# A change to a kernel

A Trainium2 kernel in Tile for eight cores. Each change is traced through the code before it is run; then its result is given, and at the end why.

## The inputs

From the reference program:

~~~python
D_MODEL = 1024
BATCH = 1
SEQ = 1024
DEPTH = 2
GRID_W = 64
CTX_LEN = 256
D_MIX = D_MODEL
HEAD_DIM = 64
A_WIDTH = D_MIX // 2
A_HEADS = A_WIDTH // HEAD_DIM
A_KV_HEADS = A_HEADS // 4
A_GROUP = A_HEADS // A_KV_HEADS
B_WIDTH = D_MIX // 4
B_GROUPS = B_WIDTH // HEAD_DIM
CHUNK = 128
C_WIDTH = D_MIX // 4
C_HEADS = C_WIDTH // HEAD_DIM
C_QK_DIM = HEAD_DIM // 2
D_FF = 256 * ((8 * D_MODEL // 3 + 255) // 256)
CONV_W = 3
Q_BLOCK = 128
ROPE_THETA = 10000.0
EPS = 1e-6
N_MOD = 6
IN_SIZES = (A_WIDTH, A_KV_HEADS * HEAD_DIM, A_KV_HEADS * HEAD_DIM,
            B_WIDTH, B_WIDTH,
            C_WIDTH, C_WIDTH, C_WIDTH)
IN_SPLITS = tuple(int(s) for s in np.cumsum(IN_SIZES)[:-1])
D_IN = int(sum(IN_SIZES))
kernel_name = "hybrid_headgroup_dit_block"
_drawn_inputs = setup_float32
def setup_float32(seed: int = 0) -> dict:
    key = jax.random.key(0)
    ks = jax.random.split(key, 26)
    nrm = lambda k, shp: jax.random.normal(k, shp, jnp.float32)
    L, D = DEPTH, D_MODEL
    return {
        "x": nrm(ks[0], (BATCH, SEQ, D)),
        "c": nrm(ks[1], (BATCH, D)),
        "ctx": nrm(ks[2], (BATCH, CTX_LEN, D)),
        "c_ctx": nrm(ks[3], (D,)),
        "w_mod": nrm(ks[4], (L, D, N_MOD * D)) * (0.5 * D ** -0.5),
        "b_mod": nrm(ks[5], (L, N_MOD * D)) * 0.01,
        "g_pre_mix": 1.0 + 0.02 * nrm(ks[6], (L, D)),
        "g_post_mix": 1.0 + 0.02 * nrm(ks[7], (L, D)),
        "w_in": nrm(ks[8], (L, D, D_IN)) * D ** -0.5,
        "gq_a": 1.0 + 0.02 * nrm(ks[9], (L, HEAD_DIM)),
        "gk_a": 1.0 + 0.02 * nrm(ks[10], (L, HEAD_DIM)),
        "gv_b": 1.0 + 0.02 * nrm(ks[11], (L, B_WIDTH)),
        "w_s": nrm(ks[12], (L, B_GROUPS, CHUNK, CHUNK)) * CHUNK ** -0.5,
        "b_s": nrm(ks[13], (L, B_GROUPS, CHUNK)) * 0.02,
        "lam_q1": nrm(ks[14], (L, C_QK_DIM)) * 0.1,
        "lam_k1": nrm(ks[15], (L, C_QK_DIM)) * 0.1,
        "lam_q2": nrm(ks[16], (L, C_QK_DIM)) * 0.1,
        "lam_k2": nrm(ks[17], (L, C_QK_DIM)) * 0.1,
        "g_sub_c": 1.0 + 0.02 * nrm(ks[18], (L, HEAD_DIM)),
        "w_out": nrm(ks[19], (L, D_MIX, D)) * D_MIX ** -0.5,
        "g_pre_ffn": 1.0 + 0.02 * nrm(ks[20], (L, D)),
        "g_post_ffn": 1.0 + 0.02 * nrm(ks[21], (L, D)),
        "w_up": nrm(ks[22], (L, D, 2 * D_FF)) * D ** -0.5,
        "w_conv": nrm(ks[23], (L, CONV_W, 2 * D_FF)) * CONV_W ** -0.5,
        "b_conv": nrm(ks[24], (L, 2 * D_FF)) * 0.02,
        "w_down": nrm(ks[25], (L, D_FF, D)) * D_FF ** -0.5,
    }
def setup_float32(seed=0):
    import zlib
    import numpy as np
    out = dict(_drawn_inputs(seed))
    spreads = {}
    factors = {'g_pre_mix': 6.336,
     'g_post_mix': 6.464,
     'gq_a': 8.0,
     'gk_a': 8.0,
     'gv_b': 8.0,
     'b_s': 8.0,
     'lam_q1': 8.0,
     'lam_k1': 6.3,
     'lam_q2': 5.409,
     'lam_k2': 3.505,
     'g_sub_c': 55.915,
     'g_pre_ffn': 5.271,
     'g_post_ffn': 7.007,
     'b_conv': 5.467}
    for name, (base, spread) in spreads.items():
        noise = np.random.default_rng([zlib.crc32(name.encode()), seed]).standard_normal(out[name].shape)
        drawn = base * np.exp(spread * noise) if base else spread * noise
        out[name] = __import__('jax').numpy.asarray(drawn.astype(out[name].dtype))
    for name, factor in factors.items():
        out[name] = (out[name] * factor).astype(out[name].dtype)
    return out
def setup_inputs():
    return {k: jnp.asarray(v).astype(jnp.bfloat16) for k, v in setup_float32(0).items()}
~~~

## The kernel

This version passes the check below. Parts that the changes do not touch are left out, as marked.

~~~python
import numpy as np
import ml_dtypes
import concourse.bass as bass
from concourse import mybir
F32 = mybir.dt.float32
BF = mybir.dt.bfloat16
H16 = mybir.dt.float16
AF = mybir.ActivationFunctionType
ALU = mybir.AluOpType
AX = mybir.AxisListType
L = 2
D = 1024
KT = 8
NX = 128
NC = 32
C0 = 130
NT = 162
NFF = 22
EPS = 1e-6
ALL8 = [list(range(8))]
# ... lines 21 to 67 left out
def _body(tc, nc, ins, outs, es, math):
# ... lines 69 to 73 left out
    wk = es.enter_context(tc.sbuf_pool(name="wk", bufs=2))
    def wtile():
        return wpool.tile([128, 4096], BF, name="wt")
# ... lines 77 to 80 left out
    def A(*args, **kw):
        i = nc.scalar.activation(*args, **kw)
        if args[2] not in (AF.Copy, AF.Square, AF.Identity):
            if fence[0] is not None:
                order(i, fence[0])
            fence[1].append(i)
        return i
    def act_set(name):
        if fence[2] == name:
            return
        i = nc.scalar.preload_act_table_set(name)
        for s in fence[1]:
            order(i, s)
        if fence[0] is not None:
            order(i, fence[0])
        fence[:] = [i, [], name]
    strict = [False, None]
    def mm(*args, **kw):
        i = nc.tensor.matmul(*args, **kw)
        if strict[0]:
            if strict[1] is not None:
                order(i, strict[1])
            strict[1] = i
        return i
# ... lines 105 to 116 left out
    LNEXP, GELU, SILU = "natural_log_exp_and_others", "gelu_apprx_tanh_and_others", "silu_and_others"
# ... lines 118 to 131 left out
    held = {}
# ... lines 133 to 136 left out
    def release(name, trigger):
        for i in held.pop(name, []):
            tc.add_manual_dep(i.ins, getattr(trigger, "ins", trigger).name,
                              mybir.DependencyInfo(mybir.DependencyClass.Sync, mybir.DependencyReason.DATA), reason="after the exchange")
# ... lines 141 to 176 left out
    def load_win(l):
        W[l]["in"] = [None] * 4
        for b in (1, 0, 3, 2):
            hold = None if l > 0 else ("mod" if b != 2 else "k0")
            wv = wtile()[:].rearrange("p (k f) -> p k f", k=8)
            ld(hold, out=wv, in_=ins["w_in"][l][:, b * 512:b * 512 + 512].rearrange("(k p) f -> p k f", p=128))
            W[l]["in"][b] = wv
            if l == 0 and b == 1:
                ld("mod", out=rope[:].rearrange("p a b -> p (a b)"),
                   in_=rtab[bass.ds(pid, 1), :, :].rearrange("o p f -> (o p) f"))
    def load_rest(l):
        W[l]["out"] = []
        for b in range(2):
            wv = (act.tile([128, 4096], BF, name="gt16") if b else wk.tile([128, 4096], BF, name="xa", bufs=1))[:].rearrange("p (k f) -> p k f", k=8)
            ld("kc%d" % l, out=wv, in_=ins["w_out"][l][:, b * 512:b * 512 + 512].rearrange("(k p) f -> p k f", p=128))
            W[l]["out"].append(wv)
        W[l]["up"] = []
        W[l]["dn"] = []
        for gi in range(11):
            wv = wtile()[:].rearrange("p (k s f) -> p k s f", k=8, s=2)
            for s in range(2):
                c = s * 2816 + gi * 256
                ld("kc%d" % l, out=wv[:, :, s, :], in_=ins["w_up"][l][:, c:c + 256].rearrange("(k p) f -> p k f", p=128))
            W[l]["up"].append(wv)
            if gi % 2 == 1 or gi == 10:
                b = gi // 2
                nk = 4 if b < 5 else 2
                w2v = wtile()[:, 0:nk * 1024].rearrange("p (k f) -> p k f", k=nk)
                ld("kc%d" % l, out=w2v, in_=ins["w_down"][l][b * 512:b * 512 + nk * 128, :].rearrange("(k p) f -> p k f", p=128))
                W[l]["dn"].append(w2v)
# ... lines 207 to 217 left out
    def gather(dst, src, pattern="R p f -> S p R f", **kw):
        with tc.collective(replica_groups=ALL8, shared_outs=[dst], sems=1) as cc:
            (recv,) = cc.sems
            cc.remote_dma_broadcast_einops(dst, src, remote_sem=recv, repeat=pattern, **kw)
            cc.wait_inc(recv, 16, acquire=[dst])
            return cc.last_trigger
    def psum(stack, name, bufs):
        return stack.enter_context(tc.psum_pool(name=name, bufs=bufs, reuse_waits="tile"))
    import contextlib
    st = contextlib.ExitStack()
    pM = psum(es, "pM", 2)
    pS = psum(es, "pS", 1)
    pp = psum(st, "pp", 5)
    def one(shape=None, dt=F32):
        return pp.tile(shape or [128, 512], dt, name="one")
    hT = act.tile([128, KT, NT], H16, name="hT")
    hL = act.tile([128, KT, NT], H16, name="hL")
    yT = act.tile([128, KT, NT], H16, name="yT")
    ksa = act.tile([128, 160], H16, name="ksa")
    ksc = act.tile([128, 2, 2, 160], H16, name="ksc")
    vsrc = act.tile([128, 390], H16, name="vsrc")
    vcs = act.tile([32, 390], H16, name="vcs")
    MS = 64.0
    kala = act.tile([128, 8, 2, 160], H16, name="kala")
    kalc = act.tile([128, 8, 8, 160], H16, name="kalc")
# ... lines 243 to 245 left out
    qc = act.tile([128, 8, NT], H16, name="qc")
# ... lines 247 to 272 left out
    msw = float(np.full(2, MS, np.float16).view(np.float32)[0])
    def fill(ap, v, after=None):
        i = nc.gpsimd.memset(ap.bitcast(F32), v)
        if after is not None:
            order(i, after)
# ... lines 278 to 283 left out
    def small(shape=None, dt=F32):
        return pS.tile(shape or [128, 512], dt, name="ms")
    def cols(dst, src, w, act=False):
        ps = one([128, 1024], BF)
# ... lines 288 to 294 left out
    cT = act.tile([128, KT, 128], F32, name="vall")
    sq0 = wk.tile([128, KT, NT], BF, name="sq", bufs=1)
    sq0c = act.tile([128, KT, 128], BF, name="c_tok")
    for src in (x_tok, c_tok):
        ps = one([128, 8, 128], BF)
        for k in range(KT):
            tr(ps[:, k, :], src[:, 128 * k:128 * k + 128], ident)
        if src is x_tok:
            nc.vector.tensor_copy(xT[:, :, 0:NX], ps[:])
            A(sq0[:, :, 0:NX], ps[:], AF.Square)
        else:
            nc.vector.tensor_copy(xT[:, :, C0:NT], ps[:, :, bass.ds(quarter * 32, 32)])
            A(sq0[:, :, NX:NT], xT[:, :, NX:NT], AF.Square)
# ... lines 308 to 311 left out
    nc.vector.tensor_reduce(mod0[:].rearrange("p a b -> p (a b)"), ms0[:].rearrange("p r f -> p f r"), axis=AX.X, op=ALU.add)
# ... lines 313 to 325 left out
    def late_mod_steps(ps):
        for i in range(80):
            mm(ps[:, 4 * i:4 * i + 4], wm[1 + i // 32][:, 128 * (i % 32):128 * (i % 32) + 128], scv, start=True, stop=True)
            yield
    def late_mod(ps):
        nc.vector.tensor_reduce(mp1[:].rearrange("p (i v) -> p i v", v=2), ps[:, 0:320].rearrange("p (i u v) -> p i v u", u=2, v=2), axis=AX.X, op=ALU.add)
        ms1 = wk.tile([128, 8, 160], F32, name="lt", bufs=1)
        gather(ms1[:], mp1[:])
        return ms1
    def late_mod2(ms1):
        order(nc.vector.tensor_reduce(mod1[:].rearrange("p a b -> p (a b)"), ms1[:].rearrange("p r f -> p f r"), axis=AX.X, op=ALU.add), lastm[0])
        nc.vector.tensor_tensor(mod1[:], mod1[:], vbm[:, 16:96].unsqueeze(2).broadcast_to([128, 80, 2]), op=ALU.add)
        make_gains(0, [1, 2, 3])
        make_gains(1, [0, 1, 2, 3])
    def bcol(v, k0, k1, i, w):
        return v[:, k0:k1, i:i + 1].broadcast_to([128, k1 - k0, w])
    def rstd_of(ps_ap, shape, name):
        r = wk.tile(shape, F32, name=name, bufs=1)
        rv = r[:]
        A(rv, ps_ap, AF.Ln, bias=epst[:])
        A(rv, rv, AF.Exp, scale=-0.5)
        return r
    def colsum(sq, n):
        ps = one()
        for k in range(KT):
            mm(ps[:, 0:n], ones_k, sq[:, k, 0:n], start=(k == 0), stop=(k == KT - 1))
# ... lines 352 to 355 left out
    lastp, lastm, lastc = [None], [None], [None]
    def prestat(src, n, sq=None, name="rs"):
        if sq is None:
            sq = wk.tile([128, KT, NT], BF, name="sq", bufs=1)
            p = None
            for e, k0, k1 in EP:
                i = A(sq[:, k0:k1, 0:n], src[:, k0:k1, 0:n], AF.Square)
# ... lines 363 to 366 left out
    def prenorm(src, n, segs, G, B, dst, sq=None, r=None, pool=False, after=None):
        f = wk.tile([128, KT, NT], F32, name="xa" if pool else "lt", bufs=1)
        if r is None:
            r = prestat(src, n, sq)
        for k0, k1 in HV:
            for a0, a1, v in segs:
                o = (nc.gpsimd if pool else nc.vector).tensor_tensor(f[:, k0:k1, a0:a1], src[:, k0:k1, a0:a1], bcol(G, k0, k1, v, a1 - a0), op=ALU.mult)
                if after is not None:
                    order(o, after)
        for e, k0, k1 in ((nc.gpsimd, 0, 8),) if pool else EP:
# ... lines 377 to 379 left out
            for a0, a1, v in segs:
                lastp[0] = e.tensor_tensor(dst(k0, k1, a0, a1), f[:, k0:k1, a0:a1], bcol(B, k0, k1, v, a1 - a0), op=ALU.add)
        return f
    def lowpart(f, segs, B, hi, lo):
        t = f
        for e, k0, k1 in EV:
            e.tensor_tensor(t[:, k0:k1], f[:, k0:k1], hi[:, k0:k1], op=ALU.subtract)
            for a0, a1, v in segs:
                e.tensor_tensor(lo[:, k0:k1, a0:a1], t[:, k0:k1, a0:a1], bcol(B, k0, k1, v, a1 - a0), op=ALU.add)
    def postnorm(acc, n, segs, G, dst=None):
        sq = wk.tile([128, KT, NT], BF, name="sq", bufs=1)
        f = wk.tile([128, KT, NT], F32, name="xa", bufs=1)
        for b in range(3):
            w = min(3, 8 - 3 * b)
            ab = acc[b][:, 0:w, 0:n]
            A(sq[:, 3 * b:3 * b + w, 0:n], ab, AF.Square)
        r = rstd_of(colsum(sq, n)[:, 0:n], [128, n], "rs")
        for b in range(3):
            w = min(3, 8 - 3 * b)
            for a0, a1, v in segs:
                nc.vector.tensor_tensor(f[:, 3 * b:3 * b + w, a0:a1], acc[b][:, 0:w, a0:a1], bcol(G, 3 * b, 3 * b + w, v, a1 - a0), op=ALU.mult)
        p = None
        for e, k0, k1 in EP:
# ... lines 403 to 405 left out
            p = e.tensor_tensor((dst or xT)[:, k0:k1, 0:n], xT[:, k0:k1, 0:n], f[:, k0:k1, 0:n], op=ALU.add)
    def view3(t):
        return t[:, 0:3 * NT].rearrange("p (a n) -> p a n", a=3)
    SX, SXC = [(0, NX, 0)], [(0, C0, 0), (C0, NT, 1)]
    rtb = cst.tile([128, 4, NT], F32, name="rtb")
    wsT = cst.tile([128, L, 4, 128], BF, name="wsT")
    wsTc = cst.tile([128, 4, 32], BF, name="wsTc")
# ... lines 413 to 417 left out
    g64 = cst.tile([64, 4], BF, name="g64")
    vg = cst.tile([128, 2, 4], F32, name="vg")
    ps = one([128, 1024], BF)
    tr(ps[0:64, 0:4], gqk[:], ident[0:4, 0:4])
    nc.vector.tensor_copy(g64[:], ps[0:64, 0:4])
    ps = one()
    for i in range(2):
        mm(ps[:, 4 * i:4 * i + 4], consts[0:64, 4 + i, :], g64[:], start=True, stop=True)
    nc.vector.tensor_copy(vg[:], ps[:, 0:8].rearrange("p (a b) -> p a b", a=2))
    def make_rtb(l, i):
        for j in range(2):
            o = nc.gpsimd.tensor_scalar(rtb[:, 2 * i + j], rope[:, j], vg[:, j, 2 * i + l:2 * i + l + 1], None, op0=ALU.mult)
            order(o, lastp[0] if l == 0 else lastc[0])
    def late_prep():
# ... lines 432 to 434 left out
        for l in range(L):
            ps = one([128, 8, 128], BF)
            for g in range(4):
                tr(ps[:, g, :], ws_raw[:, 4 * l + g, :], ident)
            A(wsT[:, l], ps[:, 0:4, :], AF.Copy)
        ps = one()
        for i in range(4):
            mm(ps[:, 128 * i:128 * i + 128], consts[0:8, 7 + i, :], bs8[:], start=True, stop=True)
        A(bsb[:].rearrange("p l a q -> p (l a q)"), ps[:], AF.Copy)
        nc.vector.tensor_copy(wsTc[:], wsT[:, 0, :, bass.ds(quarter * 32, 32)])
        nc.vector.tensor_copy(bsbc[:], bsb[:, 0, :, bass.ds(quarter * 32, 32)])
    for l in range(L):
        last = l == L - 1
        win = W[l]["in"]
        wcol = lambda k, c, n: win[c // 512][:, k, c % 512:c % 512 + n]
        nq_ = NX if last else NT
# ... lines 451 to 453 left out
        act_set(LNEXP)
        B0 = modv(l, 0)
        f = prenorm(xT, NT, SXC, gvec[:, l, 0], B0, lambda k0, k1, a0, a1: hT[:, k0:k1, a0:a1], sq=sq0 if l == 0 else None)
        if l == 0:
            make_rtb(0, 1)
            make_rtb(0, 0)
            A(cT[:], psc[:], AF.Copy)
            for k0, k1 in HV:
                A(sq0c[:, k0:k1], cT[:, k0:k1], AF.Square)
        if l > 0:
            nc.gpsimd.memset(qa[64:65], 0.0)
            nc.gpsimd.memset(qc[96:97], 0.0)
        gu = act.tile([128, 2, NT], F32, name="gu")
        def proj(cols_, n, srcs, mid=None):
            pv = view3(one())
            for i, cc_ in enumerate(cols_):
                for si, src in enumerate(srcs):
                    for k in range(KT):
                        mm(pv[:, i, 0:n], cc_(k), src[:, k, 0:n], start=(i == 0 and si == 0 and k == 0),
                           stop=(si == len(srcs) - 1 and k == KT - 1), skip_group_check=True)
# ... lines 474 to 476 left out
        def rope_a1(pv, m, n):
            b16 = wk.tile([128, 2, NT], H16, name="rb")
            sq = wk.tile([128, 2, NT], BF, name="hsq")
            A(b16[:, 0:m, 0:n], pv, AF.Copy)
            A(sq[:, 0:m, 0:n], pv, AF.Square)
            return b16, sq
        def rope_a2(pv, b16, sq, m, n, cs, sn, dsts):
            pr = view3(one())[:, 0:m, 0:n]
            mm(pr, permA, b16[:, 0:m, 0:n], start=True, stop=True)
            pm = view3(one())[:, 0:m, 0:n]
            mm(pm, blk64, sq[:, 0:m, 0:n], start=True, stop=True)
            r = wk.tile([128, 2, NT], F32, name="hr")[:, 0:m, 0:n]
            A(r, pm, AF.Ln, bias=epst[:])
            A(r, r, AF.Exp, scale=-0.5)
            t1 = wk.tile([128, 2, NT], F32, name="t1")[:, 0:m, 0:n]
            t2 = wk.tile([128, 2, NT], F32, name="t2")[:, 0:m, 0:n]
# ... lines 493 to 495 left out
            for p0, p1, a0, a1, d in dsts:
                nc.vector.tensor_tensor(d, t1[p0:p1, :, a0:a1], r[p0:p1, :, a0:a1], op=ALU.mult)
        def rope_c1(pv, n):
            f32 = wk.tile([128, 2, NT], F32, name="qn", bufs=1)[:, :, 0:n]
            A(f32, pv, AF.Copy)
            return f32
        def rope_c2(pv, f32, n, dsts):
            pr = view3(one())[:, 0:2, 0:n]
            mm(pr, permC32[:], f32, start=True, stop=True)
            t1 = wk.tile([128, 2, NT], F32, name="t1")[:, :, 0:n]
            t2 = wk.tile([128, 2, NT], F32, name="t2")[:, :, 0:n]
            nc.vector.tensor_tensor(t1, pv, rope[:, 2, 0:n].unsqueeze(1).broadcast_to([128, 2, n]), op=ALU.mult)
            nc.vector.tensor_tensor(t2, pr, rope[:, 3, 0:n].unsqueeze(1).broadcast_to([128, 2, n]), op=ALU.mult)
            nc.gpsimd.tensor_tensor(t1, t1, t2, op=ALU.add)
            for a0, a1, hi, lo in dsts:
                A(hi, t1[:, :, a0:a1], AF.Copy)
                lastc[0] = nc.gpsimd.tensor_tensor(lo, t1[:, :, a0:a1], hi, op=ALU.subtract)
        def tcol(c):
            return lambda k: wcol(k, c, 128)
        AHEAD = 2
        XK = [("x", r) for r in range(8)]
        CK = [("c", j) for j in range(2)]
        def kstat(kind, h, kt):
            if kind == "a":
                return kala[:, kt[1], h, 0:128] if kt[0] == "x" else kcca[:, h, kt[1], :]
            return kalc[:, kt[1], h, 0:128] if kt[0] == "x" else kccc[:, h, kt[1], :]
        def vmov(kt, h):
            t = vall[:, kt[1]] if kt[0] == "x" else vcall[:, kt[1]]
            return t[:, 65 * h:65 * h + 65]
        def maxima(*args):
            for _ in max_steps(*args):
                pass
        def max_steps(kind, gi, nq, off, withx, na=2, bank=None, defer=None):
            chunks = [(0, 3), (3, 6), (6, 8)]
            qt, kt_, row = (qa, kala, 64) if kind == "a" else (qc, kalc, 96)
# ... lines 531 to 537 stand in the diff
                    hk = gi if kind == "a" else hq
                    mm(dst, qt[:, hq, off:off + nq], kt_[:, ch[0]:ch[1], hk, :], start=True, stop=True)
                def direct():
                    for i in range(nd):
                        for ci, ch in enumerate(chunks):
                            n = (ch[1] - ch[0]) * 160
                            b = pM.tile([128, 512], F32, name="mt")
                            score(b[:, 0:n], i, ch)
                            lastm[0] = nc.vector.tensor_reduce(mx[:, i, ci:ci + 1], b[:, 0:n], axis=AX.X, op=ALU.max)
                            yield
                def copied():
                    for i in range(na):
                        for ci, ch in enumerate(chunks):
                            n = (ch[1] - ch[0]) * 160
                            b = bank()
# ... lines 553 to 559 stand in the diff
                            next(g_)
# ... lines 561 to 571 stand in the diff
                for i in range(4):
                    hq = 4 * gi + i if kind == "a" else 2 * i + gi
                    hk = gi if kind == "a" else hq
                    mm(b[32 * i:32 * i + 32, 0:256], qt[:, hq, off:off + nq], kt_[:, :, hk, 128:160], start=True, stop=True,
                       tile_position=(0, 32 * i), skip_group_check=True)
                yield
                nm = wk.tile([128, 4], BF, name="nm")
                nc.vector.tensor_reduce(nm[:, 0:1], b[:, 0:256], axis=AX.X, op=ALU.max, negate=True)
                mcols = [nm[:, 0:1]]
            def finish():
                b = pS.tile([128, 512], F32, name="ms")
                for i, mc in enumerate(mcols):
                    mm(b[:, 128 * i:128 * i + 128], mc.broadcast_to([128, 128]), ident, start=True, stop=True)
                bv = b[:, 0:4 * nq].rearrange("p (h q) -> p h q", h=4)
                dst = qa[:, 4 * gi:4 * gi + 4, off:off + nq] if kind == "a" else qc[:, :, off:off + nq].rearrange("p (g j) q -> p j g q", j=2)[:, gi]
                turn(A(dst[row:row + 1], bv[row:row + 1], AF.Copy, scale=1.0 / MS))
            if defer is None:
                finish()
            else:
                defer(finish)
        def scores(job, t0):
            kind, gi, nq, off, kts = job[0:5]
            b = pE.tile([128, 2, 512], F32, name="et")
            bv = b[:, :, 0:4 * nq].rearrange("p t (h q) -> p t h q", h=4)
            for t in range(2):
                if kind == "a":
                    mm(bv[:, t], kstat("a", gi, kts[t0 + t]), qa[:, 4 * gi:4 * gi + 4, off:off + nq], start=True, stop=True)
                else:
                    for g in range(4):
                        mm(bv[:, t, g], kstat("c", 2 * g + gi, kts[t0 + t]), qc[:, 2 * g + gi, off:off + nq], start=True, stop=True)
            return bv
        def expo(job, bv):
            nq = job[2]
            pt = wk.tile([128, 2, 4, nq], BF, name="pt%d" % nq, bufs=3)
            turn(A(pt[:], bv, AF.Exp, scale=0.125 if job[0] == "a" else 32.0 ** -0.5))
            return pt
        def values(job, acc, t0, pt):
            kind, gi, nq, off, kts = job[0:5]
            av = acc[0:nq, 0:260].rearrange("p (h e) -> p h e", e=65)
            for t in range(2):
                for i in range(4):
                    kt = kts[t0 + t]
                    mm(av[:, i, :], pt[:, t, i, :], vmov(kt, gi if kind == "a" else 2 + 2 * gi + i // 2),
                       start=(t0 == 0 and t == 0 and i == 0), stop=(t0 + t == len(kts) - 1), skip_group_check=True)
        def normalise(job, acc, end, defer):
            kind, gi, nq, off, kts = job[0:5]
# ... lines 618 to 620 left out
            else:
                accs = wk.tile([128, 260], F32, name="accs")
                turn(A(accs[0:nq], acc[0:nq, 0:260], AF.Copy))
            av = accs[0:nq, 0:260].rearrange("p (h e) -> p h e", e=65)
            if kind == "a":
                rl = wk.tile([128, 4], F32, name="rl")
                y = wk.tile([128, 4, 64], H16, name="yA")
                nc.vector.reciprocal(rl[0:nq], av[:, :, 64])
                e.tensor_tensor(y[0:nq], av[:, :, 0:64], rl[0:nq].unsqueeze(2).broadcast_to([nq, 4, 64]), op=ALU.mult)
                nt_, ydst = 2, yT[:, 2 * gi:2 * gi + 2, off:off + nq]
            else:
                rc = wk.tile([128, 2, 2], F32, name="rc")
                o = wk.tile([128, 2, 64], F32, name="oc")
                o2 = wk.tile([128, 2, 64], F32, name="oc2")
# ... lines 635 to 640 left out
                ss = wk.tile([128, 2], F32, name="ss2")
                for h in range(2):
                    A(o2[0:nq, h], o[0:nq, h], AF.Square, accum_out=ss[0:nq, h:h + 1])
                e.tensor_tensor(o[0:nq], o[0:nq], gs[0:nq, l].unsqueeze(1).broadcast_to([nq, 2, 64]), op=ALU.mult)
                A(ss[0:nq], ss[0:nq], AF.Ln, scale=1.0 / 64, bias=epst[0:nq])
                A(ss[0:nq], ss[0:nq], AF.Exp, scale=-0.5)
                y = wk.tile([128, 2, 64], H16, name="yC")
                e.tensor_tensor(y[0:nq], o[0:nq], ss[0:nq].unsqueeze(2).broadcast_to([nq, 2, 64]), op=ALU.mult)
                nt_, ydst = 1, yT[:, 6 + gi:7 + gi, off:off + nq]
# ... lines 650 to 653 left out
                    ps = pS.tile([128, 8, 128], H16, name="ms")
# ... lines 655 to 659 left out
            else:
                defer(finish)
        jA = (NX, 0, True)
        strict[:] = [True, None]
        ka = proj([tcol(512)], NT, (hT,))
        ka1 = rope_a1(ka, 1, NT)
        if not last:
            rc_ = prestat(cT, 128, sq0c, "rsc")
        def ka_end():
            rope_a2(ka, *ka1, 1, NT, rtb[:, 2], rtb[:, 3],
                    [(0, 128, 0, NX, ksa[:, 0:128].unsqueeze(1)), (0, 128, C0, NT, ksa[:, 128:160].unsqueeze(1))])
            trig = gather(kala[0:64], ksa[:], "R (v p) t -> S p R v t", sizes=dict(v=2))
            release("k%d" % l, trig)
            return trig
        def qa_end(half, pv, b16, sq):
            qh = qa[0:64, 4 * half:4 * half + 4, 0:nq_].rearrange("p (i v) q -> p v i q", v=2)
            rope_a2(pv, b16, sq, 2, nq_, rtb[:, 0], rtb[:, 1], [(0, 64, 0, nq_, qh[:, 0]), (64, 128, 0, nq_, qh[:, 1])])
        ktrig = ka_end()
        q0 = proj([tcol(0), tcol(128)], nq_, (hT,))
        q01 = rope_a1(q0, 2, nq_)
        lowpart(f, SXC, B0, hT, hL)
        if not last:
            hc = act.tile([128, KT, 128], H16, name="ws_raw")
            prenorm(cT, 128, [(0, 128, 1)], gvec[:, l, 0], B0, lambda k0, k1, a0, a1: hc[:, k0:k1, a0:a1], r=rc_, pool=True, after=ktrig)
        q1 = proj([tcol(256), tcol(384)], nq_, (hT,), lambda: qa_end(0, q0, *q01))
        q11 = rope_a1(q1, 2, nq_)
        if l == 0:
            late_prep()
        kcd = kalc[:].rearrange("p r (g j) t -> p r g (j t)", j=2)
# ... lines 689 to 729 stand in the diff
                mm(qcp[:, i, 0:nq_], wcol(k, 1280 + 128 * i, 128), (hT, hL)[si][:, k, 0:nq_], start=(j == 0), stop=(j % 16 == 15), skip_group_check=True)
# ... lines 731 to 786 stand in the diff
        st.close()
        def gate_rest(defer):
            for n_, ((gv, ssq), (src, n, off, wmov, bias)) in enumerate(zip(gvs, gates)):
                A(ssq[:], ssq[:], AF.Ln, scale=1.0 / 256, bias=epst[:])
                A(ssq[:], ssq[:], AF.Exp, scale=-0.5)
                vn = wk.tile([128, 256], H16, name="vn")
                nc.vector.scalar_tensor_tensor(vn[:], gv[:], ssq[:], gvb[:, l], op0=ALU.mult, op1=ALU.mult)
                def finish(vn=vn, n=n, off=off, wmov=wmov, bias=bias):
                    mx_ = small()
                    mxv = mx_[:, 0:2 * n].rearrange("p (a n) -> p a n", a=2)
                    for g in range(4):
                        o = (g % 2) * 64
                        mm(mxv[o:o + 64, g // 2, :], vn[:, 64 * g:64 * g + 64], wmov[:, g, :], start=True, stop=True)
                    tt = wk.tile([128, 2, n], F32, name="gt%d" % n, bufs=1)
                    nc.vector.tensor_tensor(tt[:], mxv, bias, op=ALU.add)
                    nc.gpsimd.tensor_tensor(yT[:, 4:6, off:off + n], tt[:], gu[:, :, off:off + n], op=ALU.mult)
                defer(3 + 2 * n_, finish)
        def lambdas():
            lp = wk.tile([128, 2, L, 32], F32, name="lp", bufs=1)
            order(nc.gpsimd.tensor_tensor(lp[:, 0], lamv[:, 0], lamv[:, 1], op=ALU.mult), lastc[0])
            nc.gpsimd.tensor_tensor(lp[:, 1], lamv[:, 2], lamv[:, 3], op=ALU.mult)
            lsum = cst.tile([128, 2, L], F32, name="lsum")
            order(nc.vector.tensor_reduce(lsum[:], lp[:], axis=AX.X, op=ALU.add), lastm[0])
            A(lsum[:], lsum[:], AF.Exp)
            for ll in range(L):
                li = 0.8 - 0.6 * math.exp(-0.3 * ll)
                nc.vector.scalar_tensor_tensor(neglam[:, ll:ll + 1], lsum[:, 1, ll:ll + 1], -li, lsum[:, 0, ll:ll + 1],
                                               op0=ALU.add, op1=ALU.subtract)
                nc.gpsimd.tensor_scalar(gs[:, ll], gsb[:, ll], 1.0 - li, None, op0=ALU.mult)
        st = contextlib.ExitStack()
        pE = psum(st, "pE%d" % l, 2)
        pA = psum(st, "pA%d" % l, 1)
        X = lambda k, g: (k, g, NX, 0, tuple(XK + CK), True)
        Cx = lambda k, g: (k, g, NC, C0, tuple(CK), False)
        a0, a1, c0, c1 = X("a", 0), X("a", 1), X("c", 0), X("c", 1)
        if last:
            jobs, mjobs = [a0, a1, c0, c1], [c0, c1]
# ... lines 824 to 838 stand in the diff
        def m_stream():
            for m in mjobs:
# ... lines 841 to 852 stand in the diff
            j, t0, pt = waiting.pop(0)
            if t0 == 0:
                accs_of[j] = pA.tile([128, 512], F32, name="ac")
            values(j, accs_of[j], t0, pt)
            if t0 + 2 >= len(j[4]):
                normalise(j, accs_of.pop(j), j is jobs[-1], lambda what: defer(3 if j[0] == "a" else 6, what))
        for j in jobs:
            for t0 in range(0, len(j[4]), 2):
                if t0 == 0:
                    while j not in mdone:
# ... lines 863 to 881 stand in the diff
        strict[0] = False
        st.close()
        st = contextlib.ExitStack()
        pp = psum(st, "pc%d" % l, 1)
        pz = psum(st, "pz%d" % l, 4)
        banks3 = lambda: [pM.tile([128, 512], F32, name="mt"), pM.tile([128, 512], F32, name="mt"), small()]
        n = NX if last else NT
        segs = SX if last else SXC
        wo = W[l]["out"]
        acc3 = banks3()
        accv3 = [view3(a) for a in acc3]
        if True:
            for i, k in enumerate((4, 5, 0, 1, 2, 3, 6, 7)):
                for m in range(8):
                    mm(accv3[m // 3][:, m % 3, 0:n], wo[m // 4][:, k, 128 * (m % 4):128 * (m % 4) + 128], yT[:, k, 0:n],
                       start=(i == 0 and m % 3 == 0), stop=(i == 7), skip_group_check=True)
        postnorm(accv3, n, segs, gvec[:, l, 2])
        H = 2 if last else 4
        nh = n + 2
        h2 = act.tile([128, KT, NT + 2], H16, name="x_tok")
        prenorm(xT, n, segs, gvec[:, l, 1], modv(l, 3),
                lambda k0, k1, a0, a1: h2[:, k0:k1, a0 + 1:a1 + 1])
        act_set(SILU)
        hs = act.tile([128, KT, H], H16, name="hs%d" % l)
        hal = act.tile([128, 10, KT * H], H16, name="hal%d" % l)
        nc.gpsimd.memset(hal[:, 0], 0.0)
        nc.gpsimd.memset(hal[:, 9], 0.0)
        for i, c_ in enumerate((1, 128, 131, 162)[:H]):
# ... lines 910 to 912 left out
        for i, c_ in enumerate((129, 0, 163, 130)[:H]):
            slot = pid + 2 if i % 2 == 0 else pid
            nc.vector.tensor_copy(h2[:, :, c_:c_ + 1], hv[:, bass.ds(slot, 1), :, i:i + 1].rearrange("p o k h -> p (o k) h"))
        gT = act.tile([128, NFF, NT], H16, name="gt16")
        acc3 = banks3()
        accv3 = [view3(a) for a in acc3]
        def down(i, ms=range(8)):
            wd = W[l]["dn"][i // 4]
            for m in ms:
                mm(accv3[m // 3][:, m % 3, 0:n], wd[:, i % 4, 128 * m:128 * m + 128], gT[:, i, 0:n],
                                 start=(i == 0 and m % 3 == 0), stop=(i == NFF - 1), skip_group_check=True)
        LAG = 3
        done = 0
        for ft in range(NFF):
            b = pz.tile([128, 2, NT + 2], F32, name="zt")
            wu = W[l]["up"][ft // 2]
            for s in range(2):
                for k in range(KT):
                    mm(b[:, s, 0:nh], wu[:, k, s, (ft % 2) * 128:(ft % 2) * 128 + 128], h2[:, k, 0:nh],
                                     start=(s == 0 and k == 0), stop=(k == KT - 1), skip_group_check=True)
            ys = []
            for s in range(2):
                z = b[:, s, 0:nh]
                ci = 44 * l + 22 * s + ft
                wv_ = lambda j: vwc[:].rearrange("p a b -> p (a b)")[:, 132 * l + 44 * j + 22 * s + ft:132 * l + 44 * j + 22 * s + ft + 1]
                y = wk.tile([128, NT], F32, name=("t1", "hr")[s])
                A(y[:, 0:n], z[:, 1:1 + n], AF.Identity, bias=vbc[:, ci:ci + 1], scale=wv_(1))
                nc.vector.scalar_tensor_tensor(y[:, 0:n], z[:, 0:n], wv_(0), y[:, 0:n], op0=ALU.mult, op1=ALU.add)
                y2 = wk.tile([128, NT], F32 if s == 0 else H16, name=("t2", "hsq")[s])
                nc.vector.scalar_tensor_tensor(y2[:, 0:n], z[:, 2:2 + n], wv_(2), y[:, 0:n], op0=ALU.mult, op1=ALU.add)
                ys.append(y2)
            sg = wk.tile([128, NT], H16, name="rb")
            A(sg[:, 0:n], ys[0][:, 0:n], AF.Silu)
# ... lines 946 to 954 left out
        act_set(LNEXP)
        xo = None if not last else act.tile([128, KT, 128], BF, name="c_tok")
        postnorm(accv3, n, segs, gvec[:, l, 3], xo)
        if not last:
            st.close()
    ot = act.tile([128, D], BF, name="x_tok")
    ps = one([128, 8, 128], BF)
# ... lines 962 to 966 left out
    oalls = [wtile()[:].rearrange("p (r f) -> p r f", r=8) for _ in range(2)]
    with tc.collective(replica_groups=ALL8, shared_outs=oalls, sems=2) as cc:
        for i in range(2):
            cc.remote_dma_broadcast_einops(oalls[i], ot[:, 512 * i:512 * i + 512], remote_sem=cc.sems[i], repeat="R p f -> S p R f")
        for i in range(2):
            cc.wait_inc(cc.sems[i], 16, acquire=[oalls[i]])
# ... lines 973 to 975 left out
~~~

## The check

Each version is built for the chip and then run in the instruction-level simulator with its race detector on. The run must end, and the outputs must be finite and agree with the reference within bounds. A version can fail by a data race, a semaphore race, a deadlock, NaN or inf, wrong values, a read of memory that it has not written, or a refusal by the build. The simulator fills memory that was never written with NaN and refuses most reads of bytes that still belong to an earlier tile. Tile gives a tile its slot at its first write; tiles of one tag take their slots in the order in which the code first writes them, while other ready work may be reordered; a deadlock over slots is found when the kernel is built. The race detector takes semaphore waits and drains, with what follows from them, as order. Queue order serves between TensorE's matmuls and transposes, except in the row-tile case below; on another engine it does not order a compute instruction's write after an earlier compute instruction's read, whatever the distance. It also counts as data races, when nothing orders them, two engines on one PSUM bank and 32-partition quadrant, reads included; two matmuls from different row tiles of one tiling mode into one bank and quadrant; and two Pool instructions in which different Q7 cores both read or both write the same 16 partitions, the cores being counted from each operand's start partition. A wait on an engine's compute instruction covers its earlier compute instructions. Most reads of SBUF or PSUM bytes last written under another tensor's name are refused, padding included.

## Change 1, to the kernel above

~~~diff
--- before.py
+++ after.py
@@ -531,7 +531,8 @@
             if withx:
                 nd = 4 - na
                 mx = wk.tile([128, nd, 3], F32, name="mx%d" % nd)
-                mc_ = wk.tile([128, 2, 1280], BF, name="mc", bufs=1)[:, 0:na]
+                if na:
+                    mc_ = wk.tile([128, 2, 1280], BF, name="mc", bufs=1)[:, 0:na]
                 nm = wk.tile([128, 4], BF, name="nm")
                 def score(dst, i, ch):
                     hq = 4 * gi + i if kind == "a" else 2 * i + gi
@@ -553,7 +554,7 @@
                             score(b[:, 0:n], nd + i, ch)
                             turn(A(mc_[:, i, 160 * ch[0]:160 * ch[1]], b[:, 0:n], AF.Copy))
                             yield
-                gens = [direct(), copied()] if nd else [copied()]
+                gens = [direct(), copied()] if na else [direct()]
                 while gens:
                     for g_ in list(gens):
                         try:
@@ -561,11 +562,11 @@
                             yield
                         except StopIteration:
                             gens.remove(g_)
-                for w in (640, 320, 160):
+                for w in (640, 320, 160) if na else ():
                     nc.vector.tensor_tensor(mc_[:, :, 0:w], mc_[:, :, 0:w], mc_[:, :, w:2 * w], op=ALU.max)
-                if nd:
-                    nc.vector.tensor_reduce(nm[:, 0:nd], mx[:], axis=AX.X, op=ALU.max, negate=True)
-                lastm[0] = nc.vector.tensor_reduce(nm[:, nd:4], mc_[:, :, 0:160], axis=AX.X, op=ALU.max, negate=True)
+                lastm[0] = nc.vector.tensor_reduce(nm[:, 0:nd], mx[:], axis=AX.X, op=ALU.max, negate=True)
+                if na:
+                    lastm[0] = nc.vector.tensor_reduce(nm[:, nd:4], mc_[:, :, 0:160], axis=AX.X, op=ALU.max, negate=True)
                 mcols = [nm[:, i:i + 1] for i in range(4)]
             else:
                 b = pM.tile([128, 512], F32, name="mt")
@@ -689,41 +690,65 @@
         qhl = wk.tile([128, 2, 2, NT], H16, name="qhl", bufs=1)
         gates = [(hT, 128, 0, wsT[:, l], bsb[:, l])] + ([] if last else [(hc, 32, C0, wsTc[:], bsbc[:])])
         ups = {}
-        kc = view3(one())
-        for j in range(32):
-            i, si, k = j // 16, j // 8 % 2, j % 8
-            mm(kc[:, i, 0:NT], wcol(k, 1536 + 128 * i, 128), (hT, hL)[si][:, k, 0:NT], start=(j == 0), stop=(j % 16 == 15), skip_group_check=True)
-            if j == 7:
-                qa_end(1, q1, *q11)
-        kc = kc[:, 0:2, 0:NT]
-        kc1 = rope_c1(kc, NT)
-        for (a0, n, dst) in ((0, 128, vsrc), (C0, 32, vcs)):
-            ps = one()
-            for (c, w, o) in ((640, 128, 0), (1792, 256, 128)):
-                for k in range(KT):
-                    mm(ps[0:n, o:o + w], hT[:, k, a0:a0 + n], wcol(k, c, w), start=(k == 0), stop=(k == KT - 1))
-            if n == 128:
-                rope_c2(kc, kc1, NT, [(0, NX, ksc[:, 0, :, 0:128], ksc[:, 1, :, 0:128]), (C0, NT, ksc[:, 0, :, 128:160], ksc[:, 1, :, 128:160])])
-            A(dst[:].rearrange("p (h e) -> p h e", e=65)[:, :, 0:64],
-              ps[0:n, 0:384].rearrange("p (h e) -> p h e", e=64), AF.Copy)
         vall = act.tile([128, 8, 390], H16, name="vall")
         vcall = act.tile([128, 2, 390], H16, name="vcall")
-        load_rest(l)
-        if not last:
-            load_win(l + 1)
-        with tc.collective(replica_groups=ALL8, shared_outs=[vall[:], vcall[:], kalc[0:96]], sems=3) as cc:
-            s1, s2, s3 = cc.sems
-            cc.remote_dma_broadcast_einops(vall[:], vsrc[:], remote_sem=s1, repeat="R p f -> S p R f")
-            for j in range(2):
-                cc.remote_dma_broadcast_einops(vcall[:, j, :], vcs[16 * j:16 * j + 16, :], remote_sem=s2, repeat="R i f -> S (R i) f")
-            for i, u in enumerate((0, 0, 1)):
-                cc.remote_dma_broadcast_einops(kcd[32 * i:32 * i + 32], ksc[:, u].rearrange("p j t -> p (j t)"), remote_sem=s3,
-                                               repeat="R (g p) f -> S p R g f", sizes=dict(g=4))
-            release("kc%d" % l, cc.last_trigger)
-            cc.wait_inc(s1, 16, acquire=[vall[:]])
-            cc.wait_inc(s2, 32, acquire=[vcall[:]])
-            cc.wait_inc(s3, 48, acquire=[kalc[0:96]])
+        slot = [0]
+        later = []
+        def defer(d, what):
+            later.append((slot[0] + d, what))
+        def run_due(all_=False):
+            for it in sorted((x for x in later if all_ or x[0] <= slot[0]), key=lambda x: x[0]):
+                later.remove(it)
+                it[1]()
         def others():
+            kc = view3(one())
+            for j in range(32):
+                i, si, k = j // 16, j // 8 % 2, j % 8
+                mm(kc[:, i, 0:NT], wcol(k, 1536 + 128 * i, 128), (hT, hL)[si][:, k, 0:NT], start=(j == 0), stop=(j % 16 == 15), skip_group_check=True)
+                yield
+                if j == 7:
+                    qa_end(1, q1, *q11)
+            kc = kc[:, 0:2, 0:NT]
+            kc1 = rope_c1(kc, NT)
+            for (a0, n, dst) in ((0, 128, vsrc), (C0, 32, vcs)):
+                ps = one()
+                for (c, w, o) in ((640, 128, 0), (1792, 256, 128)):
+                    for k in range(KT):
+                        mm(ps[0:n, o:o + w], hT[:, k, a0:a0 + n], wcol(k, c, w), start=(k == 0), stop=(k == KT - 1))
+                        yield
+                if n == 128:
+                    rope_c2(kc, kc1, NT, [(0, NX, ksc[:, 0, :, 0:128], ksc[:, 1, :, 0:128]), (C0, NT, ksc[:, 0, :, 128:160], ksc[:, 1, :, 128:160])])
+                A(dst[:].rearrange("p (h e) -> p h e", e=65)[:, :, 0:64],
+                  ps[0:n, 0:384].rearrange("p (h e) -> p h e", e=64), AF.Copy)
+            load_rest(l)
+            if not last:
+                load_win(l + 1)
+            with tc.collective(replica_groups=ALL8, shared_outs=[vall[:], vcall[:], kalc[0:96]], sems=3) as cc:
+                s1, s2, s3 = cc.sems
+                cc.remote_dma_broadcast_einops(vall[:], vsrc[:], remote_sem=s1, repeat="R p f -> S p R f")
+                for j in range(2):
+                    cc.remote_dma_broadcast_einops(vcall[:, j, :], vcs[16 * j:16 * j + 16, :], remote_sem=s2, repeat="R i f -> S (R i) f")
+                for i, u in enumerate((0, 0, 1)):
+                    cc.remote_dma_broadcast_einops(kcd[32 * i:32 * i + 32], ksc[:, u].rearrange("p j t -> p (j t)"), remote_sem=s3,
+                                                   repeat="R (g p) f -> S p R g f", sizes=dict(g=4))
+                release("kc%d" % l, cc.last_trigger)
+                cc.wait_inc(s1, 16, acquire=[vall[:]])
+                cc.wait_inc(s2, 32, acquire=[vcall[:]])
+                cc.wait_inc(s3, 48, acquire=[kalc[0:96]])
+            ub = view3(one())
+            for i in range(2):
+                for k in range(KT):
+                    mm(ub[:, i, 0:nq_], wcol(k, 768 + 128 * i, 128), hT[:, k, 0:nq_], start=(i == 0 and k == 0), stop=(k == KT - 1), skip_group_check=True)
+                    yield
+            ups["u"] = ub[:, 0:2, 0:nq_]
+            ups["v"] = []
+            for src, n, off, wmov, bias in gates:
+                ps = one()
+                for k in range(KT):
+                    mm(ps[:, 0:256], src[:, k, 0:128], wcol(k, 1024, 256), start=(k == 0), stop=(k == KT - 1))
+                    yield
+                ups["v"].append(ps)
+            gelus()
             qcp = view3(one())
             for j in range(32):
                 i, si, k = j // 16, j // 8 % 2, j % 8
@@ -731,56 +756,49 @@
                 yield
             qcp = qcp[:, 0:2, 0:nq_]
             qc1 = rope_c1(qcp, nq_)
-            ub = view3(one())
-            for i in range(2):
-                for k in range(KT):
-                    mm(ub[:, i, 0:nq_], wcol(k, 768 + 128 * i, 128), hT[:, k, 0:nq_], start=(i == 0 and k == 0), stop=(k == KT - 1), skip_group_check=True)
-                    yield
-            ups["u"] = ub[:, 0:2, 0:nq_]
+            yield
             rope_c2(qcp, qc1, nq_, [(0, nq_, qhl[:, 0, :, 0:nq_], qhl[:, 1, :, 0:nq_])])
-            ups["v"] = []
-            for src, n, off, wmov, bias in gates:
-                ps = one()
-                for k in range(KT):
-                    mm(ps[:, 0:256], src[:, k, 0:128], wcol(k, 1024, 256), start=(k == 0), stop=(k == KT - 1))
-                    yield
-                ups["v"].append(ps)
+            for g in range(4):
+                for i, u in enumerate((0, 1, 0)):
+                    if i == 1:
+                        A(qc[32 * i:32 * i + 32, 2 * g:2 * g + 2, 0:nq_], qhl[32 * g:32 * g + 32, u, :, 0:nq_], AF.Copy)
+                    else:
+                        nc.gpsimd.tensor_copy(qc[32 * i:32 * i + 32, 2 * g:2 * g + 2, 0:nq_], qhl[32 * g:32 * g + 32, u, :, 0:nq_])
+            if not last:
+                for r in range(8):
+                    fill(kalc[96:128, r].rearrange("p a t -> p (a t)"), msw, lastc[0])
+            if l == 0:
+                psl = small()
+                yield from late_mod_steps(psl)
+                ups["ms1"] = late_mod(psl)
+        def gelus():
+            act_set(GELU)
+            A(gu[:, :, 0:nq_], ups["u"], AF.Gelu_apprx_tanh)
+            for i, ps in enumerate(ups["v"]):
+                gv = wk.tile([128, 256], F32, name="gv%d" % i, bufs=1)
+                A(gv[:], ps[:, 0:256], AF.Gelu_apprx_tanh)
+                ssq = wk.tile([128, 1], F32, name="ssq")
+                junk = wk.tile([128, 256], BF, name="junk", bufs=1)
+                A(junk[:], gv[:], AF.Square, accum_out=ssq[:])
+                gvs.append((gv, ssq))
+            act_set(LNEXP)
+        gvs = []
         fill_ = others()
-        for ci, _ in enumerate(max_steps("a", 0, *jA, 2, one)):
-            for _ in range(6 if ci < 11 else 200):
+        for _ in range(24 if last else 32):
+            next(fill_)
+        for _ in max_steps("a", 0, *jA, 2, one, lambda what: defer(3, what)):
+            for _ in range(7):
                 next(fill_, None)
-        act_set(GELU)
-        A(gu[:, :, 0:nq_], ups["u"], AF.Gelu_apprx_tanh)
-        gvs = []
-        for i, ps in enumerate(ups["v"]):
-            gv = wk.tile([128, 256], F32, name="gv%d" % i, bufs=1)
-            A(gv[:], ps[:, 0:256], AF.Gelu_apprx_tanh)
-            ssq = wk.tile([128, 1], F32, name="ssq")
-            junk = wk.tile([128, 256], BF, name="junk", bufs=1)
-            A(junk[:], gv[:], AF.Square, accum_out=ssq[:])
-            gvs.append((gv, ssq))
-        act_set(LNEXP)
         for j in range(2):
             nc.vector.tensor_copy(kcca[:, :, j, :].rearrange("p v (r i) -> p v r i", i=16),
                                   kala[:, :, :, 128 + 16 * j:144 + 16 * j].rearrange("p r v i -> p v r i"))
-        for g in range(4):
-            for i, u in enumerate((0, 1, 0)):
-                if i == 1:
-                    A(qc[32 * i:32 * i + 32, 2 * g:2 * g + 2, 0:nq_], qhl[32 * g:32 * g + 32, u, :, 0:nq_], AF.Copy)
-                else:
-                    nc.gpsimd.tensor_copy(qc[32 * i:32 * i + 32, 2 * g:2 * g + 2, 0:nq_], qhl[32 * g:32 * g + 32, u, :, 0:nq_])
-        if not last:
-            for r in range(8):
-                fill(kalc[96:128, r].rearrange("p a t -> p (a t)"), msw, lastc[0])
-        if l == 0:
-            psl = small()
-            lm = late_mod_steps(psl)
-        for ci, _ in enumerate(max_steps("a", 1, *jA, 2, one)):
-            if l == 0:
-                for _ in range(8 if ci < 11 else 100):
-                    next(lm, None)
-            if l == 0 and ci == 11:
-                ms1 = late_mod(psl)
+        for _ in max_steps("a", 1, *jA, 2, one, lambda what: defer(2, what)):
+            for _ in range(6 if last else 12):
+                next(fill_, None)
+            slot[0] += 1
+            run_due()
+        for _ in fill_:
+            pass
         for j in range(2):
             nc.vector.tensor_copy(kccc[:, :, j, :].rearrange("p a (r i) -> p a r i", i=16),
                                   kalc[:, :, :, 128 + 16 * j:144 + 16 * j].rearrange("p r a i -> p a r i"))
@@ -824,15 +842,7 @@
         else:
             da0, da1, dc0, dc1 = Cx("a", 0), Cx("a", 1), Cx("c", 0), Cx("c", 1)
             jobs, mjobs = [a0, a1, da0, da1, c0, dc0, dc1, c1], [c0, da0, da1, c1, dc0, dc1]
-        slot = [0]
-        later = []
         rows_ = {}
-        def defer(d, what):
-            later.append((slot[0] + d, what))
-        def run_due(all_=False):
-            for it in sorted((x for x in later if all_ or x[0] <= slot[0]), key=lambda x: x[0]):
-                later.remove(it)
-                it[1]()
         def row_of(m):
             if m in rows_:
                 rows_.pop(m)()
@@ -841,12 +851,19 @@
                 def put(what, m=m):
                     rows_[m] = what
                     defer(2, lambda: row_of(m))
-                for _ in max_steps(*m[0:4], m[5], 1, lambda: pM.tile([128, 512], F32, name="mt"), put):
+                for _ in max_steps(*m[0:4], m[5], 0, None, put):
                     yield
                 mdone.append(m)
         mdone = [a0, a1]
         ms_ = m_stream()
         waiting = []
+        base = slot[0]
+        pulled = [0.0]
+        def pull(n):
+            pulled[0] += n
+            while pulled[0] >= 1:
+                pulled[0] -= 1
+                next(ms_, None)
         accs_of = {}
         gate_rest(defer)
         def retire():
@@ -863,19 +880,19 @@
                         next(ms_, None)
                     row_of(j)
                 bv = scores(j, t0)
+                pull(1)
                 if len(waiting) == 2:
                     retire()
                 waiting.append((j, t0, expo(j, bv)))
-                for _ in range(3):
-                    next(ms_, None)
+                pull(1.4)
                 slot[0] += 1
                 run_due()
-                if l == 0 and slot[0] == 5:
+                if l == 0 and slot[0] == base + 5:
                     lambdas()
                     make_rtb(1, 1)
                     make_rtb(1, 0)
-                if l == 0 and slot[0] == 12:
-                    late_mod2(ms1)
+                if l == 0 and slot[0] == base + 14:
+                    late_mod2(ups["ms1"])
         retire()
         run_due(True)
         retire()
~~~

### Trace

**Step 1. The hunks in order.**
- `max_steps`, top: `mc_` exists only if `na`; `mx` gets `nd = 4 - na` columns (tag `mx4` at `na=0`).
- `gens`: `[direct(), copied()] if na else [direct()]`.
- Tail: the folds of `mc_` and its reduce run only if `na`; the reduce of `mx` into `nm[:, 0:nd]` is unconditional.
- Front block: the K-c projection, the V projections, `load_rest`, `load_win` and the three-semaphore collective move into generator `others()`. `slot`, `later`, `defer`, `run_due` move up.
- `others()` now also holds u, v, `gelus()`, q-c, the `qc` copies, the `kalc` fills and the late-mod matmuls into `psl = small()` (pool `pS`, tag `ms`).
- Driver: 32 or 24 pulls first, 7 per step of group a0, 12 or 6 per step of a1. The max finishes are deferred by 3 and 2 slots.
- Job loop: `base`, `pull`, `na=0` for `m_stream`, `late_mod2` at `base + 14`.

**Step 2. `na=0`.** `nd` is 4, so `mx` is [128,4,3]. `direct()` writes 4 x 3 columns from chunks of 480, 480 and 320 columns, all within a 512-column bank. The reduce then fills `nm[:, 0:4]`. `mc_` is named only in `copied()`, which is not created, and in guarded lines. Every byte read is written. For `na=2`, columns 0:2 come from `mx` and 2:4 from `mc_`; the code is complete there too.

**Step 3. Names and moved reads.** Does `gelus()` see `gvs` before it exists? `gvs = []` precedes the first `next(fill_)`. Does a1 read `qa` half 1 before it is written? `qa_end(1, q1, *q11)` runs on resuming after `j == 7`, the ninth pull, and both layers pull at least 24 before a0. `ups["u"]` and `ups["v"]` are set before `gelus()`. `ups["ms1"]` is set inside the generator, which `for _ in fill_: pass` empties before the jobs. The `kccc` copy, which reads `kalc`, also follows that drain, and the collective acquires `kalc[0:96]`.

**Step 4. Pool `pp`, tag `one`, 5 slots.** Live counts in code order:
- At `qa_end`: `kc`, `q1`, `pr`, `pm`: 4.
- In the V part: `kc`, `ps`, `pr`, plus a score bank whose reader `turn(A(mc_...))` follows at once: 4 at most.
- In u and v: `ub` and two gate tiles, plus a score bank: 4. They are read by `gelus()` before `qcp` is first written.
- In q-c: `qcp`, `pr`, a score bank: 3.

No allocation needs a sixth slot, so this tag does not block.

**Step 5. Pool `pS`, tag `ms`, one slot.** `pS = psum(es, "pS", 1)`. Its users in this region are `small()`, so `psl`, and `finish()` of the maxima: `b = pS.tile([128, 512], F32, name="ms")`. Can a deferred finish fall inside `psl`'s life? Layer 0 decides it, since only there `if l == 0: psl = small()`.

Yields of `others()` at l = 0:
- K-c: 32 (total 32)
- V: 2 x 16 (64)
- u: 16 (80)
- gates: 2 x 8 (96)
- q-c: 32 (128)
- the bare `yield`: 129
- `late_mod_steps`: 80, being yields 130 to 209

Pulls:
- Initial: 32.
- a0: `direct()` yields 2 x 3 = 6 and `copied()` 6, so 12 trips of 7 pulls = 84, total 116. At the end of a0, `defer(3, finish)` is recorded with `slot[0] = 0`, hence due at slot 3. No `run_due` stands in a0's loop.
- a1 trip 1: 128 pulls, slot 1, nothing due.
- a1 trip 2: pulls 129 to 140. Past 129 the code does `rope_c2`, the `qc` copies, the fills and `psl = small()`; late matmuls i = 0 to 10 are issued, the first of them giving `psl` the only slot. Slot 2, nothing due.
- a1 trip 3: pulls 141 to 152, late matmuls i = 11 to 22. Slot 3, and `run_due()` calls a0's `finish()`.
- `psl` is read only by `late_mod(ps)`, after i = 79. Pull 209 is reached in trip 8 (116 + 96 = 212), so that reduce is traced in trip 8.

The finish therefore first writes a second `ms` tile between late matmuls 22 and 23, with `psl` still unread.

**Step 6. Could the late matmuls overtake the finish and free the slot?** Both go through `mm`, and `strict[:] = [True, None]` was set before `ka`; it becomes False only after the jobs. With it, `order(i, strict[1])` ties each matmul to the previous one in code order. Late matmul 23 thus follows the finish's fourth matmul, by `mm(b[:, 128 * i:128 * i + 128], mc.broadcast_to([128, 128]), ident, ...)`. The body of `order` is left out; its uses all place the first argument after the second. The ring:
- the finish's first matmul needs the `pS` slot, held by `psl`;
- `psl` is released only after the `tensor_reduce` in `late_mod`;
- that reduce reads columns 0:320, so it needs late matmuls 23 to 79;
- those matmuls are ordered behind the finish's matmuls.

Nothing in the ring depends on timing.

**Step 7. Had the previous code this overlap?** There a0 called `finish()` immediately, before `psl = small()`; a1's finish came after `late_mod(psl)` at `ci == 11`, in the generator's tail. The two users never nested. Deferral creates the nesting.

**Step 8. Remaining places.** At l = 1 there is no `psl`, so a0's finish at slot 3 takes a free slot. a1's finish is due at 12 + 2 = 14 at l = 0, after the generator is drained, so it does not nest. `late_mod2` at `base + 14` is within the slots of eight jobs (5 + 5 + 1 + 1 + 5 + 1 + 1 + 5 = 24). In `m_stream`, `direct()` takes `pM` banks whose reducer follows each score at once. Jobs still wait for `mdone`, then call `row_of(j)`.

**Step 9. Weighing.** The one fault found is the slot cycle on tag `ms` at layer 0. It is fixed by counts in the printed code and holds on every schedule, since the matmul chain forbids the only reordering that would free the slot. The forecast is a deadlock over slots, which should be reported while the kernel is built, before any value or race could be checked.

Verdict before the run: it deadlocks (chance of passing: 4 in 100).

### Result

The version deadlocked.

~~~text
concourse.bass_interp.DeadlockException: Deadlock detected!
Tile ms_834 (needed by I-835, InstMatmult from kernel.py::99) is waiting for a slot of tag 'ms' (without tag= or offset=, a tile's tag is its name) of pool 'pS' (bufs=1); all of that tag's slots are held by ms_807.
Tile wt_605 (needed by I-606, InstDMACopy from kernel.py::134) is waiting for a slot of tag 'wt' (without tag= or offset=, a tile's tag is its name) of pool 'wring' (bufs=7); all of that tag's slots are held by wt_164, wt_166, wt_168, wt_594, wt_597, wt_600, wt_602.
If the tiles on a line above must be live at the same time, raise bufs= for their tag or give some of them another tag.
Core 0, ins I-609, InstDMACopy from kernel.py::134 deadlocked waiting for instruction I-606, InstDMACopy from kernel.py::134 to start in instruction I-609
Core 0, ins I-611, InstDMACopy from kernel.py::134 deadlocked waiting for instruction I-609, InstDMACopy from kernel.py::134 to start in instruction I-611
Core 0, ins I-623, InstDMACopy from kernel.py::134 deadlocked waiting for instruction I-619, InstDMACopy from kernels/tile_own_a
~~~

## Trying a fix

Step 5, with the order of step 6, already found this fault. The message's `ms_834` is the deferred maxima tile, and `ms_807`, which holds the only slot of `pS`, is `psl`. The `wt_605` lines likely follow from the stuck late matmuls. The repair gives `psl` a `pp` slot, which keeps the deferral.

~~~diff
--- before.py
+++ after.py
@@ -769,5 +769,5 @@
                     fill(kalc[96:128, r].rearrange("p a t -> p (a t)"), msw, lastc[0])
             if l == 0:
-                psl = small()
+                psl = one()
                 yield from late_mod_steps(psl)
                 ups["ms1"] = late_mod(psl)
~~~

`psl` now shares tag `one` with one score bank; `qcp` and `pr` may linger behind their readers, so at most four of five slots are live. The PSUM total stays the same, and `late_mod` reads `psl` before `st.close()`. The deferred finish finds `ms` free. The risk is a second fault that the deadlock hid: the moved Pool and ScalarE work, the two `nm` slots in `m_stream`, or an order that left-out lines impose. Chance of passing: 69 in 100.

The patched version passed the check.

The run confirms that the slot cycle is gone and that none of the risks named in the forecast shows in this check; the patched version was not run on a chip. The patch cures the fault: the deferral and the moved work stay, no explicit order is added, and `psl` costs one of the five `pp` slots until `late_mod` has read it. The code shows no other place to mend. That the stuck `wt` line follows from the late matmuls stays a guess, since the loading of `wm` is left out.

## Why change 1 failed

The deciding rule is the message's: a slot stays held until its tile is released. A second tile of a one-slot tag must therefore not be needed by work that the first tile's last read waits for. Before the change, group a0's finish ran at once, ahead of `psl = small()`, and a1's came after `late_mod(psl)`, so the two uses of `ms` never nested.

On a chip. The build stops while the instructions are being ordered, so no program exists and nothing reaches a chip.

The trace in hindsight. The forecast was right. Steps 5 and 6 decided it, and both hold. A recount agrees: 32 initial pulls plus 12 trips of 7 give 116; the bare `yield` is the 129th; matmuls 0 to 10 fall in trip 2 and 11 to 22 in trip 3, when `slot[0]` becomes 3. The reduce is traced on the 210th pull, which lies in trip 8 (pulls 201 to 212).

Step 6 rested on `order`, whose body is left out, and read it from its uses; the deadlock fits that reading. The trace did not foresee the message's `wt` line. The patched version's pass agrees with step 3 on the moved reads. It also fits the live counts of step 4: `pp` had room for `psl` as well.

To carry over. When work is deferred or moved into an interleaved generator, count the steps to see whether a tag's next tile is first written while its slots (here the only one) are all held, and whether a forced order, here that of the matmuls, blocks the reads that would free a slot.
